# A change to a kernel

A Trainium2 kernel in raw Bass. Each change is traced through the code before it is run; then its result is given, and at the end why.

## The inputs

From the reference program:

~~~python
D_MODEL = 1024
BATCH = 1
SEQ = 256
DEPTH = 2
N_META = 16
ATT_BLOCK = 128
ATT_HEADS = 16
ATT_HEAD_DIM = 64
DN_HEADS = 8
DN_HEAD_DIM = 128
DN_CONV = 4
DN_CHUNK = 64
FFN_DIM = 2816
FFN_CONV = 3
N_ATTN_LAYERS = (DEPTH + 1) // 2
N_DN_LAYERS = DEPTH // 2
ATT_HD = ATT_HEADS * ATT_HEAD_DIM
DN_HD = DN_HEADS * DN_HEAD_DIM
ATT_IN = 4 * ATT_HD + ATT_HEADS
DN_IN = 4 * DN_HD + 2 * DN_HEADS
EPS = 1e-6
NEG = -1e30
N_A = DEPTH // 2
N_B = DEPTH - N_A
H_A = 16
NOPE_A = 64
ROPE_A = 32
V_A = 64
Q_LORA = 768
KV_LORA = 256
WIDTH_A = H_A * V_A
QBLOCK = 128
H_B = 16
HD_B = 64
WIDTH_B = H_B * HD_B
MOBA_BLOCK = 256
MOBA_TOPK = 3
QCHUNK = 8
THETA = 10000.0
LN_EPS = 1e-5
RMS_EPS = 1e-6
ALPHA = (2 * DEPTH) ** 0.25
BETA = (8 * DEPTH) ** (-0.25)
_drawn_inputs = setup_inputs
def setup_inputs(seed=0):
    out = dict(first_inputs(seed))
    for name, value in second_inputs(seed + 1).items():
        if name != "x":
            out[name + "_2"] = value
    return out
def setup_inputs(seed=0):
    import zlib
    import numpy as np
    out = dict(_drawn_inputs(seed))
    spreads = {}
    factors = {'mla_q_norm_2': 8.0, 'mla_kv_norm_2': 8.0}
    for name, (base, spread) in spreads.items():
        noise = np.random.default_rng([zlib.crc32(name.encode()), seed]).standard_normal(out[name].shape)
        drawn = base * np.exp(spread * noise) if base else spread * noise
        out[name] = __import__('jax').numpy.asarray(drawn.astype(out[name].dtype))
    for name, factor in factors.items():
        out[name] = (out[name] * factor).astype(out[name].dtype)
    return out
~~~

## The kernel

This version passes the check below. Parts that the changes do not touch are left out, as marked.

~~~python
from contextlib import ExitStack
import numpy as np
import concourse.bass as bass
from concourse import mybir
F32 = mybir.dt.float32
F32R = mybir.dt.float32r
ALU = mybir.AluOpType
ACT = mybir.ActivationFunctionType
AX = mybir.AxisListType.X
P = 128
D = 1024
KT = D // P
META = 16
# ... lines 14 to 19 left out
DNH = 8
C = 96
NC = 3
TP = C * NC
PAD = TP - T
# ... lines 25 to 34 left out
def tables():
    t = {}
    t["ident"] = np.eye(P)
    t["ones"] = np.ones((P, P))
    t["head_ones"] = np.kron(np.eye(2), np.ones((64, 64)))
    sel = np.zeros((P, P))
    sel[32:40] = sel[96:104] = 1.0
    t["sum_gc"] = sel
    sel = np.zeros((P, C))
    sel[0:8] = sel[64:72] = 1.0
    t["sum_beta"] = sel
# ... lines 46 to 86 left out
    plain, cos, sin = np.ones((64, SEQ)), np.cos(angles(32))[0:32], np.sin(angles(32))[0:32]
# ... lines 88 to 90 left out
def table_columns():
    at, where = 0, {}
    for name, a in tables().items():
        where[name] = (a.shape[0], at, a.shape[1])
        at += a.shape[1]
# ... lines 96 to 113 left out
KIND = {name: kind for name, kind, _ in STREAM}
UNITS = {name: n for name, _, n in STREAM}
# ... lines 116 to 126 left out
        before = self.base + self.n
# ... lines 128 to 135 left out
def build(nc, x, table, params, w, out):
# ... lines 137 to 142 left out
    ctx = ExitStack()
    with ctx:
        def sb(name, shape, rows=P):
            return ctx.enter_context(nc.sbuf_tensor(name, [rows, *shape], F32))
        def sem(name):
            return ctx.enter_context(nc.semaphore(name))
        bank = [ctx.enter_context(nc.psum_tensor(f"bank{i}", [P, 512], F32)) for i in range(8)]
        ARENA = 73600
        X_AT, O_AT = ARENA, ARENA + 2 * 4 * KT * T
        SLAB = O_AT + 2 * 4 * KT * T
        slab_at = (nc.sbuf_base + 63) // 64 * 64
        ctx.enter_context(nc.sbuf_tensor("slab", [P, SLAB // 4 + 16], F32))
        class Place:
            def __init__(self, at, end):
                self.at, self.end = at, end
            def __call__(self, name, shape, rows=P, dtype=F32):
                got = nc.alloc_sbuf_tensor_at(name, [rows, *shape], dtype, offset=slab_at + self.at)
                self.at += (4 * int(np.prod(shape)) + 31) // 32 * 32
                assert self.at <= self.end, (name, self.at, self.end)
                return got
        kept = tcol["mla_q"][1]
        tab = sb("tab", [kept])
        par = sb("par", [pw])
        raw = sb("raw", [4, CHUNK])
        w_hi = ctx.enter_context(nc.sbuf_tensor("w_hi", [P, 4, CHUNK], F32R))
        w_lo = ctx.enter_context(nc.sbuf_tensor("w_lo", [P, 4, CHUNK], F32R))
        h = sb("h", [KT, T])
        m = sb("m", [KT, T])
        put_x, put_o = Place(X_AT, O_AT), Place(O_AT, SLAB)
        x_hi, x_lo = put_x("x_hi", [KT, T], dtype=F32R), put_x("x_lo", [KT, T], dtype=F32R)
        o_hi, o_lo = put_o("o_hi", [KT, T], dtype=F32R), put_o("o_lo", [KT, T], dtype=F32R)
        x_op, o_op = (x_hi, x_lo), (o_hi, o_lo)
        sq = sb("sq", [SLOTS, T])
        root = sb("root", [T])
# ... lines 177 to 185 stand in the diff
        def pr(name):
            at, n = pcol[name]
            return par[:, at:at + n]
        ident, ones, head_ones = tb("ident"), tb("ones"), tb("head_ones")
        eps = {"rms": tb("rms_eps"), "ln": tb("ln_eps")}
        tokens_in = [sem("tokens_in_0"), sem("tokens_in_1")]
        prime_out = sb("prime_out", [1])
        primed = sem("primed")
        s_in, tables_in, mla_in = sem("s_in"), sem("tables_in"), sem("mla_in")
        early = tcol["rot64"][1]
        loaded = [sem(f"chunk{i}_loaded") for i in range(4)]
        hi_done, lo_done, chunk_used = sem("hi_done"), sem("lo_done"), sem("chunk_used")
        xt_ready, xh_ready, x_ready, ones_ready = sem("xt_ready"), sem("xh_ready"), sem("x_ready"), sem("ones_ready")
        act_step, dve_step, pool_step = sem("act_step"), sem("dve_step"), sem("pool_step")
        sq_ready, sq_used = sem("sq_ready"), sem("sq_used")
        sum_done, root_done = sem("sum_done"), sem("root_done")
        h_ready, m_ready = sem("h_ready"), sem("m_ready")
        z_ready = sem("z_ready")
# ... lines 204 to 220 left out
        SC = META + META + P + T
        rows_a = put("rows_a", [16, SC], P, F32R)
        c_2 = put("c_2", [SC])
# ... lines 224 to 247 left out
        rows_d = put("rows_d", [DNH, TP], dtype=F32R)
        put.at = 0
        d_in = put("d_in", [DNH, TP], C)
        stage_at = put.at
        q_st, k_st, v_st = put("q_st", [TP]), put("k_st", [TP]), put("v_st", [TP])
        e_row = put("e_row", [TP])
        t_dec, dec = put("t_dec", [TP], C), put("dec", [TP], C)
        at_1, at_2 = put("at_1", [TP], C), put("at_2", [TP], C)
        put.at = stage_at
        d_tr = put("d_tr", [DNH, TP], C)
        a_tr = put("a_tr", [DNH, TP], C)
        kn_all, qd_all = put("kn_all", [DNH, TP]), put("qd_all", [DNH, TP])
        qk_all = put("qk_all", [DNH, TP], C)
        vb_all = put("vb_all", [DNH, NC, P], C)
        bg = put("bg", [TP])
# ... lines 263 to 267 left out
        g_pad = put_o("g_pad", [TP], 64)
        sd_a, sd_b, sd_c = (put_o(n, [T], 64) for n in ("sd_a", "sd_b", "sd_c"))
        put_x.at = X_AT
        x_st = put_x("x_st", [4, TP], C)
# ... lines 272 to 277 left out
        dn = {n: sem("dn_" + n) for n in (
            "tap", "conv", "sq", "ssq", "root", "st", "v_st", "gate", "row", "vt", "vt_out", "kk", "kt",
            "kt_out", "beta", "dec_t", "dec", "erow", "a1", "a2", "at", "qk", "qd", "kcopy", "prep", "bg", "bgt",
            "pair", "clear", "x", "x_out", "dd", "d", "t", "d_in", "ks", "r", "u", "u_out", "o", "o_out", "s_up", "s_new",
            "osq", "osum", "oroot", "ohi", "olo", "oinv", "onorm", "ospread", "zero", "negexp", "bgt_out", "eg", "ot")}
        block = ctx.enter_context(nc.Block())
        out_names = [n for n, kind, _ in STREAM if kind in ("out", "down")]
# ... lines 285 to 289 left out
        def split_hi(act, name, u, q):
# ... lines 291 to 294 left out
            nc.scalar.activation(w_hi[:, q, 0:wd], raw[:, q, 0:wd], ACT.Copy).then_inc(hi_done, 1)
# ... lines 296 to 306 left out
        def product(dst, q, w0, src, k, cols, first, last, m_cols=P):
            c0, c1 = cols
            hi, lo = w_hi[:, q, w0:w0 + m_cols], w_lo[:, q, w0:w0 + m_cols]
            nc.tensor.matmul(dst, hi, src[0][:, k, c0:c1], start=first, stop=False)
            nc.tensor.matmul(dst, hi, src[1][:, k, c0:c1], start=False, stop=False)
            return nc.tensor.matmul(dst, lo, src[0][:, k, c0:c1], start=False, stop=last)
        @block.sync
        def _(sp):
# ... lines 315 to 348 left out
        sum_order = [n for n, _ in REDUCE[:10]] + ["mean1", "var1", "mean2", "var2"]
        sum_no = {n: i + 1 for i, n in enumerate(sum_order)}
        root_no = {n: i + 1 for i, (n, _) in enumerate(REDUCE)}
# ... lines 352 to 356 left out
        def sum_tile(pe, name, j, tiles, cols, static_j=None, where=7):
# ... lines 358 to 360 left out
            first = static_j is None and j == 0
            last = static_j is None and j == tiles - 1
            slot = sj % 2 if name in ("post0", "post1", "post2", "post3") else n % SLOTS
            mm = nc.tensor.matmul(bank[where][:, cols[0]:cols[1]], ones, sq[:, slot, cols[0]:cols[1]],
                                  start=first, stop=last)
# ... lines 366 to 369 left out
            nc.scalar.activation(prime_out[:], eps["rms"], ACT.Sqrt).then_inc(primed, 1)
        PRIMES = ["pre0", "post0", "post1", "post2", "post3", "lat_q", "var1", "var2"]
        def rms_root(act, name, count, cols, dst, where=7, e="rms"):
            act.wait_ge(sq_used, sq0[name] + dict(REDUCE)[name])
            nc.scalar.activation(dst[:, cols[0]:cols[1]], bank[where][:, cols[0]:cols[1]], ACT.Sqrt,
                                 bias=eps[e], scale=1.0 / count).then_inc(root_done, 1)
        def invert_root(dve, st, name, cols, src, dst):
            dve.wait_ge(root_done, root_no[name])
            st(nc.vector.reciprocal(dst[:, cols[0]:cols[1]], src[:, cols[0]:cols[1]]))
            st.settle()
        def pre_norm_act(act, name, cols, h_base, between=None):
            for j in range(KT):
                if h_base is None:
                    if j % (KT // 2) == 0:
                        act.wait_ge(tokens_in[j // (KT // 2)], 16)
                else:
                    act.wait_ge(h_ready, h_base + j + 1)
                square(act, h[:, j, cols[0]:cols[1]], name, j, cols)
            if between:
# ... lines 389 to 394 stand in the diff
        def x_split_act(act, src, cols, base, ready):
            for j in range(KT):
                act.wait_ge(ready[0], ready[1] + j + 1)
                nc.scalar.activation(x_hi[:, j, cols[0]:cols[1]], src[:, j, cols[0]:cols[1]], ACT.Copy).then_inc(xh_ready, 1)
        def x_split_dve(dve, src, cols, base, j):
            dve.wait_ge(xh_ready, base + j + 1)
            nc.vector.tensor_tensor(x_lo[:, j, cols[0]:cols[1]], src[:, j, cols[0]:cols[1]],
                                    x_hi[:, j, cols[0]:cols[1]].bitcast(F32), ALU.subtract).then_inc(x_ready, 1)
        def pre_norm_dve(dve, st, name, gain, cols):
            invert_root(dve, st, name, cols, root, rstd)
            base = KT * int(name[3])
            for j in range(KT + 1):
                if j < KT:
                    nc.vector.scalar_tensor_tensor(m[:, j, cols[0]:cols[1]], h[:, j, cols[0]:cols[1]], gain[:, j:j + 1],
                                                   rstd[:, cols[0]:cols[1]], ALU.mult, ALU.mult).then_inc(xt_ready, 1)
                if j:
                    x_split_dve(dve, m, cols, base, j - 1)
        def post_norm_dve(dve, st, name, gain, cols):
            invert_root(dve, st, name, cols, root, rstd)
# ... lines 414 to 425 left out
        def out_pe(pe, wname, norm, src, src_tiles, cols, first_wait, mean=False):
# ... lines 427 to 441 left out
            def add(j, static=None):
                if mean:
                    pe.wait_ge(z_ready, ZB[wname] + j + 1)
                    mm = nc.tensor.matmul(bank[7][:, c0:c1], ones, m[:, j, c0:c1], start=j == 0, stop=j == KT - 1)
# ... lines 446 to 480 left out
        def out_act(act, wname, norm, cols):
# ... lines 482 to 484 left out
            def tile(j, r):
# ... lines 486 to 488 left out
                nc.scalar.activation(m[:, j, c0:c1], bank[b_out + r][:, c0:c1], ACT.Copy).then_inc(m_ready, 1)
# ... lines 490 to 578 left out
        def pe_project(pe, f, p, aw):
# ... lines 580 to 586 left out
            def feature(s, dst, width=P, part=None):
                q, w0, op, t0, n = src[s]
                weights_here(pe, name, p, q)
                for k in part or range(n):
                    if s == "q" and isinstance(p, int) and p == 0:
                        aw(pe, k)
                    mm = product(dst, q, w0 + k * width, op, t0 + k, cols, k == 0, k == n - 1)
# ... lines 594 to 606 left out
            def sides():
# ... lines 608 to 616 left out
                else:
                    nc.tensor.matmul(bank[0][:, 0:n], tb("rot64"), q_raw[:, 0:n], start=True, stop=True).then_inc(q_side, 1)
                    pe.wait_ge(k_copied, copied)
                    nc.tensor.matmul(bank[1][:, 0:n], tb("rot64"), k_raw[:, 0:n], start=True, stop=True).then_inc(k_side, 1)
            def values():
# ... lines 622 to 627 left out
                for b, (b0, b1) in enumerate(blocks(f)):
                    dst = bank[2][:, b * P:(b + 1) * P]
                    for k in range(n):
                        hi, lo = (t_[:, t0 + k, b0:b0 + P] for t_ in op)
                        wk = slice(w0 + k * P, w0 + (k + 1) * P)
                        nc.tensor.matmul(dst, hi, w_hi[:, q, wk], start=k == 0, stop=False)
                        nc.tensor.matmul(dst, hi, w_lo[:, q, wk], start=False, stop=False)
                        mm = nc.tensor.matmul(dst, lo, w_hi[:, q, wk], start=False, stop=k == n - 1)
# ... lines 636 to 640 left out
                if KT - 1 in part:
                    mm.then_inc(chunk_used, 1)
            def turn_values():
                if f == 1:
                    return
                pe.wait_ge(vf_ready, p + 4 * f + 1)
                for b, (b0, b1) in enumerate(blocks(f)):
                    mm = nc.tensor.transpose(bank[2][0:b1 - b0, b * P:(b + 1) * P], v_f[:, b0 - c0:b1 - c0], ident)
                mm.then_inc(vt_done, 1)
            return queries, keys, sides, values, gates, turn_values
        def pe_scores(pe, f, p):
            g = p + 8 * f
            c0, c1 = span(f)
            pe.wait_ge(q_ready, g + 1)
            pe.wait_ge(k_ready, g + 1)
            wait(pe, o_taken, g)
            wait(pe, pt_taken, 2 * g)
            if f < 2:
                pe.wait_ge((rows_ready, kr_ready)[f], 1 if f == 1 or isinstance(p, int) and p == 0 else 2)
# ... lines 660 to 666 stand in the diff
                    r = slice(64 * hh, 64 * hh + 64)
                    if f == 1:
                        mm = nc.tensor.matmul(dst, q_h[:, hh * SEQ + q0 - c0:hh * SEQ + q1 - c0],
                                              (k_n, k_1)[hh][:, 0:n], start=True, stop=True)
                    else:
                        mm = nc.tensor.matmul(dst, q_n[r, q0 - c0:q0 - c0 + P], k_n[r, 0:n], start=f == 2, stop=f == 2 or b == len(part) - 1)
                    if b == len(part) - 1:
                        mm.then_inc(s_done, 1)
        def pe_transposes(pe, f, p):
            g = p + 8 * f
            sc = s_cols(f)
            for hh in range(2):
                pe.wait_ge(p_ready, 2 * g + hh + 1)
                dst = (bank[6], bank[4])[hh]
                if f == 0:
                    lay = [(1, META, META + P, 0), (2, META, META + P, P), (2, META + P, T, 2 * P)]
                else:
                    lay = [(0, 0, P, 0), (1, 0, P, P), (1, P, 2 * P, 2 * P)]
                for b, k0, k1, at in lay:
                    mm = nc.tensor.transpose(dst[0:P, at:at + P], p_e[0:P, hh, sc[b][0] + k0:sc[b][0] + k1], ident)
                if f == 0:
                    for b in (1, 2):
                        mm = nc.tensor.transpose(bank[7][0:META, 256 * hh + (b - 1) * P:256 * hh + b * P],
                                                 p_e[0:P, hh, sc[b][0]:sc[b][0] + META], ident)
                    mm = nc.tensor.transpose(dst[0:META, 384:384 + META], p_e[0:META, hh, 0:META], ident[0:META, 0:META])
                mm.then_inc(pt_done, 1)
        def pe_outputs(pe, f, p):
# ... lines 694 to 701 left out
            for i, (r, b, (d0, d1), at) in enumerate(part):
                for hh in range(2):
                    probs = pt0[:, hh, :] if at is None else pt[:, hh, at[0]:at[1]]
                    mm = nc.tensor.matmul(bank[5][64 * hh:64 * hh + 64, d0:d1], v_s[r, b, 64 * hh:64 * hh + 64], probs,
                                          start=i == 0, stop=i == len(part) - 1)
            mm.then_inc(o_done, 1)
        def attention_pe(pe, f):
# ... lines 709 to 713 left out
            def step(p):
                first = isinstance(p, int) and p == 0
                queries, keys, sides, values, gates, turn_values = pe_project(pe, f, p, aw)
                queries()
                if not first:
# ... lines 719 to 723 left out
                if f == 1:
                    gates(range(before))
                    if not first:
                        pe_transposes(pe, f, p - 1)
                else:
                    if not first:
# ... lines 730 to 733 left out
                if not first:
# ... lines 735 to 743 left out
        def small_pe(pe, name, dst, width):
            for q in range(4):
                weights_here(pe, name, 0, q)
                for t_ in range(2):
# ... lines 748 to 750 left out
                    mm = product(dst, q, t_ * width, x_op, k, (META, T) if name == "w_k_rope" else (0, T),
# ... lines 752 to 757 left out
        def attention_act(act, st, f):
            c0, c1 = span(f)
            n = c1 - c0
            def copy_q(p):
# ... lines 762 to 765 left out
                if f == 0:
                    st(nc.scalar.activation(q_raw[:, 0:n], bank[0][:, 0:n], ACT.Copy))
                    nc.scalar.activation(q_sq[:, 0:n], bank[0][:, 0:n], ACT.Square).then_inc(q_copied, 1)
                else:
                    nc.scalar.activation(q_raw[:, 0:n], bank[0][:, 0:n], ACT.Copy).then_inc(q_copied, 1)
            def copy_k(p):
                if f == 1:
# ... lines 773 to 775 left out
                    nc.scalar.activation(k_n[0:64, 0:n], bank[1][0:64, 0:n], ACT.Copy)
                    nc.scalar.activation(k_1[64:P, 0:n], bank[1][64:P, 0:n], ACT.Copy).then_inc(k_ready, 1)
                    return
                act.wait_ge(chunk_used, projected(f, p, "k"))
                if f == 0:
                    st(nc.scalar.activation(k_raw[:, 0:n], bank[1][:, 0:n], ACT.Copy))
                    nc.scalar.activation(k_sq[:, 0:n], bank[1][:, 0:n], ACT.Square).then_inc(k_copied, 1)
                else:
                    nc.scalar.activation(k_raw[:, 0:n], bank[1][:, 0:n], ACT.Copy).then_inc(k_copied, 1)
# ... lines 785 to 793 left out
            def exps(p):
                g = p + 8 * f
                for hh in range(2):
                    act.wait_ge(max_ready, 2 * g + hh + 1)
                    bl = list(enumerate(zip(blocks(f), s_cols(f))))
                    for b, ((q0, q1), (s0, s1)) in bl:
                        r = slice(0, q1 - q0)
                        ins = nc.scalar.activation(p_e[r, hh, s0:s1], s_m[r, hh, s0:s1], ACT.Exp, bias=mx[r, hh, b:b + 1],
                                                   scale=SCALE[f], accum_out=rs[r, hh, b:b + 1])
# ... lines 803 to 806 left out
            def pt_copies(p):
                g = p + 8 * f
                for hh in range(2):
                    act.wait_ge(pt_done, 2 * g + hh + 1)
                    src = (bank[6], bank[4])[hh]
                    if f == 0:
                        nc.scalar.activation(pt0[:, hh, 0:META], src[0:META, 384:384 + META], ACT.Copy)
                        if hh:
                            nc.scalar.activation(pt0[:, :, META:T], bank[7][0:META, :].rearrange("p (h t) -> p h t", h=2),
                                                 ACT.Copy)
                    nc.scalar.activation(pt[:, hh, :], src[:, 0:384], ACT.Copy).then_inc(pt_taken, 1)
            def value_rows(p):
                if f != 1:
                    act.wait_ge(chunk_used, projected(f, p, "v"))
                    nc.scalar.activation(v_f[:, 0:n], bank[2][:, 0:n], ACT.Copy).then_inc(vf_ready, 1)
            def value_copy(p):
# ... lines 823 to 829 left out
                if f == 0:
                    nc.scalar.activation(v_s[0:META, 0, :], bank[2][0:META, 0:P], ACT.Copy)
                    nc.scalar.activation(v_s[:, 1:3, :], bank[2][:, P:3 * P], ACT.Copy).then_inc(v_ready, 1)
                else:
                    nc.scalar.activation(v_s[:, 0:2, :], bank[2][:, 0:2 * P], ACT.Copy).then_inc(v_ready, 1)
# ... lines 835 to 873 left out
        def attention_dve(dve, st, f):
# ... lines 875 to 877 left out
            mask = tb("mask_a") if f == 0 else tb("mask_b")
            def maxima(p):
# ... lines 880 to 882 left out
                for hh in range(2):
                    dve.wait_ge(s_done, 2 * g + hh + 1)
                    src = bank[5 - hh]
                    if f == 0:
                        r = slice(0, META)
                        st(nc.vector.tensor_tensor(s_m[r, hh, 0:META], src[r, 0:META], mask[r, 0:META], ALU.add))
# ... lines 889 to 892 left out
                    nc.vector.tensor_tensor(s_m[:, hh, lo:hi], src[:, lo:hi], mask[:, lo:hi], ALU.add).then_inc(s_taken, 1)
                    dve.wait_ge(s_taken, 2 * g + hh + 1)
                    for b, ((q0, q1), (s0, s1)) in enumerate(zip(blocks(f), sc)):
                        r = slice(0, q1 - q0)
                        st(nc.vector.tensor_reduce(mx[r, hh, b:b + 1], s_m[r, hh, s0:s1], AX, ALU.max, negate=True))
                    st.settle()
                    nc.vector.tensor_scalar(mx[:, hh, :], mx[:, hh, :], SCALE[f], None, ALU.mult).then_inc(max_ready, 1)
            def norm(p, which):
                g = p + 8 * f
                raw, t_, dst, side, ready, bk = {
# ... lines 903 to 915 left out
                if f == 0:
# ... lines 917 to 920 left out
                    nc.vector.scalar_tensor_tensor(dst[:, 0:n], raw[:, 0:n], gain, t_sin[:, 0:n], ALU.mult,
# ... lines 922 to 924 left out
                cos, sin = tb("cos64"), tb("sin64")
                dve.wait_ge(side, p + 9)
                st(nc.vector.tensor_tensor(t_sin[rr, 0:n], src, sin, ALU.mult))
                st(nc.vector.tensor_tensor(dst[rr, 0:n], raw[rr, 0:n], cos, ALU.mult))
                st.settle()
                nc.vector.tensor_tensor(dst[rr, 0:n], dst[rr, 0:n], t_sin[rr, 0:n], ALU.add).then_inc(ready, 1)
            def norm_k(p):
                if f == 2:
                    dve.wait_ge(q_ready, p + 17)
                    dve.wait_ge(k_side, p + 9)
                    st(nc.vector.tensor_tensor(t_sin[:, 0:n], bank[1][:, 0:n], tb("sin64"), ALU.mult))
                    st(nc.vector.tensor_tensor(k_n[:, 0:n], k_raw[:, 0:n], tb("cos64"), ALU.mult))
# ... lines 937 to 940 left out
            def probs(p):
                g = p + 8 * f
                for hh in range(2):
                    dve.wait_ge(exp_done, 2 * g + hh + 1)
                    st(nc.vector.reciprocal(ri[:, hh, :], rs[:, hh, :]))
                    st.settle()
                    for b, ((q0, q1), (s0, s1)) in enumerate(zip(blocks(f), sc)):
                        r = slice(0, q1 - q0)
                        ins = nc.vector.tensor_scalar(p_e[r, hh, s0:s1], p_e[r, hh, s0:s1], ri[r, hh, b:b + 1], None, ALU.mult)
# ... lines 950 to 976 left out
            if f == 0:
# ... lines 978 to 987 left out
                full = slice(SC - T, SC)
                st(nc.vector.tensor_scalar(rows_a[0:16, 0, full], z, -8.0, None, ALU.mult))
                st.settle()
                st(nc.vector.tensor_copy(c_2[0:16, full], rows_a[0:16, 0, full].bitcast(F32)))
                st(nc.vector.tensor_tensor(c_2[32:48, full], sp_b[0:16], rows_a[0:16, 0, full].bitcast(F32), ALU.subtract))
                st.settle()
                st(nc.vector.tensor_copy(c_2[:, META:SC - T], c_2[:, SC - T:SC - T + META + P]))
                st(nc.vector.tensor_copy(c_2[:, 0:META], c_2[:, SC - T:SC - T + META]))
                st.settle()
                nc.vector.tensor_tensor(rows_a[:, 0:2, :], c_2[:].unsqueeze(1).to_broadcast([P, 2, SC]),
                                        tb("own_head_a")[:, 0:2].unsqueeze(2).to_broadcast([P, 2, SC]),
# ... lines 999 to 1051 left out
        def ffn_act(act, st, f):
            c0, c1 = ffn_span(f)
            o0 = 0 if f == 0 else META
            def taps(u, r):
                g = u * 2 + (r + FT * f)
                for half, y in ((0, g_y), (1, u_y)):
# ... lines 1058 to 1060 left out
                    nc.scalar.activation(y[:, r, o0:T], bank[2 * r + half][:, o0:T], ACT.Copy,
                                         scale=conv_w(f, u * 2 + r, half, 2)).then_inc(tap_ready, 1)
            def rest(u, r):
# ... lines 1064 to 1069 left out
                nc.scalar.activation(hid_op[0][:, u * 2 + r, o0:T], hid[:, r, o0:T], ACT.Copy).then_inc(hid_hi_ready, 1)
# ... lines 1071 to 1112 left out
                    g = u * 2 + (r + FT * f)
                    pool.wait_ge(gelu_done, g + 1)
                    if not (isinstance(u, int) and u == 0 and f == 0):
                        pool.wait_ge(hid_ready, g - 1)
                    nc.gpsimd.tensor_tensor(hid[:, r, o0:T], g_e[:, r, o0:T], u_y[:, r, o0:T], ALU.mult).then_inc(prod_ready, 1)
            unit(0)
            with pool.Fori(1, FT // 2) as u:
                unit(u)
        def dn_pe(pe):
            def feature(d, which):
                weights_here(pe, "w_dn", d, which)
                for k in range(KT):
                    mm = product(bank[which][:, 0:T], which, k * P, x_op, k, (0, T), k == 0, k == KT - 1)
                mm.then_inc(chunk_used, 1)
            def prepare(d):
                pe.wait_ge(dn["st"], 2 * d + 2)
                pe.wait_ge(dn["v_st"], d + 1)
                pe.wait_ge(rows_ready, 3)
                pe.wait_ge(dn["bgt_out"], 1)
# ... lines 1132 to 1138 stand in the diff
                for b, src in ((6, k_st), (7, q_st)):
                    for c in range(NC):
                        cc = slice(c * C, (c + 1) * C)
                        mm = nc.tensor.matmul(bank[b][0:C, cc], k_st[:, cc], src[:, cc], start=True, stop=True)
                mm.then_inc(dn["kk"], 1)
            def prepare_keys(d):
                pe.wait_ge(dn["vt_out"], 3 * d + 3)
                for c in range(NC):
                    mm = nc.tensor.transpose(bank[5][0:C, c * P:(c + 1) * P], k_st[:, c * C:(c + 1) * C], ident)
# ... lines 1148 to 1156 stand in the diff
                    else:
                        wait(pe, dn["conv"], 3 * d if not first else 0)
                    feature(d, which)
# ... lines 1160 to 1165 stand in the diff
                nc.tensor.matmul(bank[0][:, 0:T], ones, q_sq[:, 0:T], start=True, stop=True).then_inc(dn["ssq"], 1)
                pe.wait_ge(dn["conv"], 3 * d + 2)
                pe.wait_ge(dn["sq"], 2 * d + 2)
                nc.tensor.matmul(bank[1][:, 0:T], ones, k_sq[:, 0:T], start=True, stop=True).then_inc(dn["ssq"], 1)
                if not first:
                    prepare_keys(d - 1)
            small_pe(pe, "w_beta_a", bank[4][:, 0:T], 64)
            step(0)
            pe.wait_ge(dn["bg"], 2)
            for c in range(NC):
                mm = nc.tensor.transpose(bank[5][0:C, c * 64:(c + 1) * 64], bg[0:64, c * C:(c + 1) * C], ident[0:64, 0:64])
            mm.then_inc(dn["bgt"], 1)
# ... lines 1178 to 1185 stand in the diff
                pe.wait_ge(dn["d_in"], n - DNH + 1)
                wait(pe, dn["x_out"], n - DNH - 1)
                for c in range(NC):
                    cc = slice(c * C, (c + 1) * C)
                    mm = nc.tensor.matmul(bank[n % 2][0:C, cc], a_tr[:, n % DNH, cc], d_in[:, n % DNH, cc], start=True, stop=True)
                mm.then_inc(dn["x"], 1)
            def update(n):
                pe.wait_ge(dn["x_out"], n - DNH + 1)
                pe.wait_ge(dn["d"], n - 1)
                for c in range(NC):
                    cc = slice(c * C, (c + 1) * C)
                    mm = nc.tensor.matmul(bank[2 + n % 2][0:C, cc], x_slot(n)[:, cc], d_tr[:, n % DNH, cc], start=True, stop=True)
                mm.then_inc(dn["dd"], 1)
            def turn(n):
                pe.wait_ge(dn["d"], n + 1)
                wait(pe, dn["d_in"], n - 1)
                for c in range(NC):
                    cc = slice(c * C, (c + 1) * C)
# ... lines 1204 to 1213 left out
            def squares(hd):
# ... lines 1215 to 1217 left out
                nc.tensor.matmul(bank[6][0:DNH, 0:T], tb("row_of")[:, hd * DNH:(hd + 1) * DNH], sq[:, hd % 2, :],
                                 start=hd == 0, stop=hd == DNH - 1).then_inc(dn["osum"], 1)
            for c in range(NC):
# ... lines 1221 to 1239 left out
                def third(hd):
                    g = c * DNH + hd
                    pe.wait_ge(dn["u_out"], g + 1)
                    wait(pe, dn["o_out"], g - 1)
                    if c:
                        nc.tensor.matmul(bank[4 + hd % 2][:, 0:C], s_t[:, hd, :], qd_all[:, hd, cc], start=True, stop=False)
                    nc.tensor.matmul(bank[4 + hd % 2][:, 0:C], u_st[:, hd % 2, :], qk_all[:, hd, cc], start=c == 0,
                                     stop=True).then_inc(dn["o"], 1)
                    if c < NC - 1:
                        wait(pe, dn["s_new"], g - 1)
                        nc.tensor.matmul(bank[6 + hd % 2][:, 0:P], kd_all[:, hd, c, :], u_st[:, hd % 2, :], start=True,
                                         stop=True).then_inc(dn["s_up"], 1)
                for hd in range(DNH + (2 if c < NC - 1 else 4)):
                    if hd < DNH:
                        first_half(hd)
                    if 0 <= hd - 1 < DNH:
                        second_half(hd - 1)
                    if 0 <= hd - 2 < DNH:
# ... lines 1258 to 1263 stand in the diff
                nc.tensor.matmul(bank[4 + hd % 2][:, 0:T], tb("row_to")[:, hd * P:(hd + 1) * P], rstd[0:DNH, 0:T],
                                 start=True, stop=True).then_inc(dn["ospread"], 1)
            def o_wait(pe_, k):
                pe_.wait_ge(dn["olo"], k + 1)
            out_pe(pe, "w_dn_out", "post2", o_op, KT, (META - CONV_PAST, T), o_wait)
        def dn_conv_w(d, which, tap):
            cw = pr("dn_conv").rearrange("p (h a t) -> p h a t", h=DNH, a=3)
            return cw[:, d, which, tap:tap + 1]
        def dn_act(act, st):
            bb = slice(32, 40)
            small_splits(act, split_hi, "w_beta_a")
            act.wait_ge(chunk_used, chunk("w_beta_a", 0, 3) + 1)
            act.wait_ge(dn["zero"], 1)
            nc.scalar.activation(bg[0:8, PAD:TP], bank[4][0:8, 0:T], ACT.Sigmoid).then_inc(dn["bg"], 1)
            act.wait_ge(z_known, 2)
            st(nc.scalar.activation(sd_a[bb], sd_c[bb], ACT.Abs))
            st.settle()
            st(nc.scalar.activation(sd_b[bb], sd_a[bb], ACT.Exp, scale=-1.0))
            nc.scalar.activation(neg_a[bb], pr("a_log")[bb], ACT.Exp).then_inc(dn["negexp"], 1)
            st.settle()
            nc.scalar.activation(sd_a[bb], sd_b[bb], ACT.Ln, bias=ones[bb, 0:1]).then_inc(ln_done, 1)
            def tap(d, which, y):
                act.wait_ge(chunk_used, chunk("w_dn", d, which) + 1)
                nc.scalar.activation(y[:, 0:T], bank[which][:, 0:T], ACT.Copy, scale=dn_conv_w(d, which, 3)).then_inc(dn["tap"], 1)
            def silu_sq(d, which, y, s):
                act.wait_ge(dn["conv"], 3 * d + which + 1)
# ... lines 1290 to 1292 left out
            def main(d):
                first = isinstance(d, int) and d == 0
                wait(act, dn["st"], 2 * d if not first else 0)
# ... lines 1296 to 1301 left out
            def value(d):
                act.wait_ge(dn["conv"], 3 * d + 3)
                if not (isinstance(d, int) and d == 0):
                    act.wait_ge(dn["vt"], d)
                nc.scalar.activation(v_st[:, PAD:TP], v_y[:, 0:T], ACT.Silu).then_inc(dn["v_st"], 1)
# ... lines 1307 to 1313 left out
            def prep_values(d):
                act.wait_ge(dn["vt"], d + 1)
                for c in range(NC):
                    nc.scalar.activation(vb_all[:, d, c, :], bank[5][0:C, c * P:(c + 1) * P], ACT.Copy,
                                         scale=bg_t[:, c, bass.ds(d, 1)]).then_inc(dn["vt_out"], 1)
            def prep_decays(d):
# ... lines 1320 to 1322 left out
                nc.scalar.activation(e_row[:], bank[4][:, 0:TP], ACT.Exp).then_inc(dn["erow"], 1)
                nc.scalar.activation(dec[:], t_dec[:], ACT.Exp).then_inc(dn["dec"], 1)
                act.wait_ge(dn["erow"], d + 1)
                st(nc.scalar.activation(g_last[:, d, :], e_row[:].rearrange("p (c t) -> p c t", c=NC)[:, :, C - 1],
                                        ACT.Copy))
            def prep_keys(d):
                act.wait_ge(dn["kt"], d + 1)
                act.wait_ge(dn["dec"], d + 1)
                for c in range(NC):
                    nc.scalar.activation(kd_all[:, d, c, :], bank[5][0:C, c * P:(c + 1) * P], ACT.Copy,
# ... lines 1333 to 1343 left out
            nc.scalar.activation(bg_t[:], bank[5][0:C, 0:NC * 64], ACT.Copy).then_inc(dn["bgt_out"], 1)
# ... lines 1345 to 1365 left out
            for n in range((LEVELS - 1) * DNH):
                act.wait_ge(dn["t"], n + 1)
                src, dst = by_chunk(bank[4 + n % 2][0:C, 0:TP]), by_chunk(d_in[:, n % DNH, :])
                if n >= DNH:
                    src, dst = lower(src, n // DNH), lower(dst, n // DNH)
                nc.scalar.activation(dst, src, ACT.Copy).then_inc(dn["d_in"], 1)
            for c in range(NC):
                for hd in range(DNH + (1 if c < NC - 1 else 2)):
                    if hd < DNH:
# ... lines 1375 to 1379 left out
                        nc.scalar.activation(u_st[:, hd % 2, :], bank[2 + hd % 2][0:C, 0:P], ACT.Copy).then_inc(dn["u_out"], 1)
                    if 1 <= hd <= DNH:
                        g = c * DNH + hd - 1
                        act.wait_ge(dn["o"], g + 1)
                        nc.scalar.activation(o_raw[:, hd - 1, c * C:(c + 1) * C], bank[4 + (hd - 1) % 2][:, 0:C],
                                             ACT.Copy).then_inc(dn["o_out"], 1)
                    if c == NC - 1 and hd >= 2:
                        act.wait_ge(dn["o_out"], 2 * DNH + hd - 1)
                        wait(act, dn["osum"], hd - 3)
                        nc.scalar.activation(sq[:, hd % 2, :], o_raw[:, hd - 2, PAD:TP], ACT.Square).then_inc(dn["osq"], 1)
# ... lines 1390 to 1392 left out
            for hd in range(DNH):
                act.wait_ge(dn["ot"], hd + 1)
                nc.scalar.activation(o_hi[:, hd, :], o_gate[:, hd, :], ACT.Copy).then_inc(dn["ohi"], 1)
            out_act(act, "w_dn_out", "post2", (META - CONV_PAST, T))
        def dn_dve(dve, st):
# ... lines 1398 to 1408 left out
            st(nc.vector.tensor_scalar(g_pad[bb, PAD:TP], sd_c[bb], neg_a[bb], None, ALU.mult))
# ... lines 1410 to 1414 left out
            def conv(d, which, y):
                dve.wait_ge(dn["tap"], 3 * d + which + 1)
                for back in (1, 2, 3):
# ... lines 1418 to 1422 left out
                    else:
                        ins.then_inc(dn["conv"], 1)
            def norms(d):
                for which, (y, s, dst, scale) in enumerate(((q_y, q_sq, q_st, P ** -0.5), (k_y, k_sq, k_st, 1.0))):
# ... lines 1427 to 1434 left out
                    nc.vector.scalar_tensor_tensor(dst[:, PAD:TP], y[:, 0:T], scale, t_sin[:, 0:T], ALU.mult,
                                                   ALU.mult).then_inc(dn["st"], 1)
            def prep_decays(d):
                dve.wait_ge(dn["row"], d + 1)
                wait(dve, dn["dec"], d)
                for c in range(NC):
                    cc = slice(c * C, (c + 1) * C)
                    nc.vector.scalar_tensor_tensor(t_dec[:, cc], bank[4][0:C, cc], bg_t[:, c, bass.ds(d + 32, 1)], tb("later"),
                                                   ALU.subtract, ALU.add).then_inc(dn["dec_t"], 1)
            def prep(d):
# ... lines 1445 to 1449 left out
                nc.vector.tensor_tensor(at_1[:], bank[6][0:C, 0:TP], dec[:], ALU.mult).then_inc(dn["a1"], 1)
                nc.vector.tensor_tensor(qk_all[:, d, :], bank[7][0:C, 0:TP], dec[:], ALU.mult).then_inc(dn["qk"], 1)
                dve.wait_ge(dn["a2"], d + 1)
                dve.wait_ge(dn["beta"], d + 1)
                nc.vector.tensor_tensor(a_tr[:, d, :], at_2[:], bank[4][0:C, 0:TP], ALU.mult).then_inc(dn["at"], 1)
            def convs(d):
                conv(d, 0, q_y)
                conv(d, 1, k_y)
                if not (isinstance(d, int) and d == 0):
                    split_lo(dve, "w_dn", d, 3)
                conv(d, 2, v_y)
# ... lines 1461 to 1468 left out
            st(nc.vector.tensor_copy(rows_d[0:64, 0, :], bg[0:64]))
            st.settle()
            nc.vector.tensor_tensor(bg[64:128], bg[0:64], rows_d[0:64, 0, :].bitcast(F32), ALU.subtract).then_inc(bg_split, 1)
            dve.wait_ge(bg_split, 1)
            dve.wait_ge(dn["bgt"], 1)
            st(nc.vector.tensor_copy(bg[0:64], rows_d[0:64, 0, :].bitcast(F32)))
            st.settle()
            nc.vector.tensor_tensor(rows_d[:], bg[:].unsqueeze(1).to_broadcast([P, DNH, TP]),
                                    tb("own_head").unsqueeze(2).to_broadcast([P, DNH, TP]), ALU.mult).then_inc(rows_ready, 1)
# ... lines 1478 to 1495 left out
            for n in range(DNH):
                dve.wait_ge(dn["pair"], n + 1)
                nc.vector.tensor_tensor(by_chunk(d_tr[:, n, :]), tb("ident_c").unsqueeze(1).to_broadcast([C, NC, C]),
                                        by_chunk(x_st[:, n % 4, :]), ALU.subtract).then_inc(dn["d"], 1)
            for n in range(DNH, LEVELS * DNH + 1):
                if n < LEVELS * DNH:
# ... lines 1502 to 1505 left out
                    masks = tb("levels")[:, (lv - 1) * C:lv * C].unsqueeze(1).to_broadcast([C, NC, C])
                    nc.vector.tensor_tensor(lower(by_chunk(x_slot(n)), lv), lower(by_chunk(bank[n % 2][0:C, 0:TP]), lv),
                                            lower(masks, lv), ALU.mult).then_inc(dn["x_out"], 1)
                if n > DNH:
                    k, lv = n - 1, (n - 1) // DNH
                    dve.wait_ge(dn["dd"], k - DNH + 1)
                    nc.vector.tensor_tensor(upper(by_chunk(d_tr[:, k % DNH, :]), lv), upper(by_chunk(d_tr[:, k % DNH, :]), lv),
                                            upper(by_chunk(bank[2 + k % 2][0:C, 0:TP]), lv), ALU.subtract).then_inc(dn["d"], 1)
# ... lines 1514 to 1535 left out
            for hd in range(DNH + 2):
                if hd < DNH:
                    dve.wait_ge(dn["ospread"], hd + 1)
                    nc.vector.scalar_tensor_tensor(o_raw[:, hd, PAD:TP], o_raw[:, hd, PAD:TP], pr("o_gain"),
                                                   bank[4 + hd % 2][:, 0:T], ALU.mult, ALU.mult).then_inc(dn["onorm"], 1)
                if 0 <= hd - 1 < DNH:
                    dve.wait_ge(dn["onorm"], hd)
                    nc.vector.tensor_tensor(o_gate[:, hd - 1, :], o_raw[:, hd - 1, PAD:TP], o_gate[:, hd - 1, :],
# ... lines 1544 to 1562 left out
        def dn_pool(pool):
            def step(d):
                pool.wait_ge(dn["a1"], d + 1)
                wait(pool, dn["at"], d)
                nc.gpsimd.tensor_tensor(by_chunk(at_2[:]), by_chunk(at_1[:]), tb("strict").unsqueeze(1).to_broadcast([C, NC, C]),
# ... lines 1568 to 1572 left out
            for n in range(DNH):
# ... lines 1574 to 1576 left out
                nc.gpsimd.tensor_tensor(by_chunk(x_st[:, n % 4, :]), by_chunk(a_tr[:, n, :]),
                                        tb("pairs").unsqueeze(1).to_broadcast([C, NC, C]), ALU.mult).then_inc(dn["pair"], 1)
# ... lines 1579 to 1584 left out
        def latent_pe(pe):
# ... lines 1586 to 1600 left out
            nc.tensor.matmul(bank[5][:, c0:c1], tb("rot32"), kr_raw[:], start=True, stop=True).then_inc(kr_rot, 1)
# ... lines 1602 to 1607 left out
        def latent_act(act, st):
# ... lines 1609 to 1611 left out
            def tile(j):
                act.wait_ge(chunk_used, out_tile_done("w_latent", j))
                nc.scalar.activation(m[:, j, c0:c1], bank[j % 2][:, c0:c1], ACT.Copy).then_inc(z_lat, 1)
# ... lines 1615 to 1617 left out
            def high(j):
                act.wait_ge(lat_t, j + 1)
                nc.scalar.activation(lat_op[0][:, j, c0:c1], m[:, j, c0:c1], ACT.Copy).then_inc(lat_hi_ready, 1)
# ... lines 1621 to 1630 left out
            nc.scalar.activation(kr_raw[:], bank[5][:, c0:c1], ACT.Copy).then_inc(kr_seen, 1)
# ... lines 1632 to 1634 left out
        def latent_dve(dve, st):
# ... lines 1636 to 1656 left out
            for j in range(QL, KT):
                scaled(j)
            small_splits(dve, split_lo, "w_k_rope")
            for j in range(QL, KT):
                low(j)
            dve.wait_ge(kr_seen, 1)
            st(nc.vector.tensor_tensor(kr_cos[:], kr_raw[:], tb("cos32"), ALU.mult))
            dve.wait_ge(kr_rot, 1)
            st(nc.vector.tensor_tensor(kr_sin[:], bank[5][:, c0:c1], tb("sin32"), ALU.mult))
            st.settle()
            st(nc.vector.tensor_tensor(k_n[64:P, 0:SEQ], kr_cos[64:P], kr_sin[64:P], ALU.add))
            nc.vector.tensor_tensor(k_1[0:64], kr_cos[0:64], kr_sin[0:64], ALU.add).then_inc(kr_ready, 1)
        gains = {"pre0": pr("mix_pre")[:, 0:KT], "post0": pr("mix_post")[:, 0:KT],
                 "pre1": pr("ffn_pre")[:, 0:KT], "post1": pr("ffn_post")[:, 0:KT],
                 "pre2": pr("mix_pre")[:, KT:], "post2": pr("mix_post")[:, KT:],
                 "pre3": pr("ffn_pre")[:, KT:], "post3": pr("ffn_post")[:, KT:]}
        FULL, TAIL, LAST = (0, T), (META - CONV_PAST, T), (META, T)
        @block.tensor
        def _(pe):
# ... lines 1676 to 1695 stand in the diff
        @block.scalar
        def _(act):
# ... lines 1698 to 1706 stand in the diff
            pre_norm_act(act, "pre0", FULL, None, constants_and_first_weight)
            small_splits(act, split_hi, "w_forget")
            act.wait_ge(chunk_used, chunk("w_forget", 0, 3) + 1)
            nc.scalar.activation(sp_c[0:16], bank[7][0:16, 0:T], ACT.Identity, bias=pr("b_forget")[0:16]).then_inc(z_known, 1)
            act.wait_ge(z_known, 1)
            st(nc.scalar.activation(sp_a[0:16], sp_c[0:16], ACT.Abs))
            st.settle()
            st(nc.scalar.activation(sp_b[0:16], sp_a[0:16], ACT.Exp, scale=-1.0))
            st.settle()
            nc.scalar.activation(sp_a[0:16], sp_b[0:16], ACT.Ln, bias=ones[0:16, 0:1]).then_inc(ln_done, 1)
            attention_act(act, st, 0)
            out_act(act, "w_attn_out", "post0", FULL)
            pre_norm_act(act, "pre1", FULL, 0)
            ffn_act(act, st, 0)
            pre_norm_act(act, "pre2", FULL, 8)
            dn_act(act, st)
            pre_norm_act(act, "pre3", TAIL, 16)
            ffn_act(act, st, 1)
# ... lines 1725 to 1730 left out
        def _(dve):
# ... lines 1732 to 1769 left out
        def _(pool):
            pool.wait_ge(rows_ready, 1)
            nc.gpsimd.tensor_tensor(rows_a[:, 2:16, :], c_2[:].unsqueeze(1).to_broadcast([P, 14, SC]),
                                    tb("own_head_a")[:, 2:16].unsqueeze(2).to_broadcast([P, 14, SC]),
# ... lines 1774 to 1783 left out
def lay_out(inp):
    f32 = np.float32
    def cols(wm, c0, n):
        b = wm[:, c0:c0 + n]
        return b.reshape(b.shape[0] // P, P, n).transpose(1, 0, 2).reshape(P, -1)
# ... lines 1789 to 1807 left out
    def gather(wm_, parts):
        return cols(np.concatenate([wm_[:, c:c + n] for c, n in parts], 1), 0, sum(n for _, n in parts))
# ... lines 1810 to 1823 left out
    def put(name, a, r0=0):
        at, n = where[name]
        a = a.reshape(a.shape[0], -1)
        assert a.shape[1] == n, (name, a.shape, n)
        par[r0:r0 + a.shape[0], at:at + n] = a
# ... lines 1829 to 1852 left out
def kernel(**inputs):
# ... lines 1854 to 1865 left out
    aps = {k: nc.dram_tensor(k, v.shape, F32, kind="ExternalInput").ap() for k, v in arrays.items()}
# ... lines 1867 to 1871 left out
~~~

## The check

Each version is built for the chip and then run in the instruction-level simulator with its race detector on. The run must end, and the outputs must be finite and agree with the reference within bounds. A version can fail by a data race, a semaphore race, a deadlock, NaN or inf, wrong values, a read of memory that it has not written, or a refusal by the build. The simulator fills memory that was never written with NaN and refuses most reads of bytes that still belong to an earlier tile.

## Change 1, to the kernel above

~~~diff
--- before.py
+++ after.py
@@ -177,9 +177,8 @@
         rstd = sb("rstd", [T])
         root2 = sb("root2", [T])
         rstd2 = sb("rstd2", [T])
-        ones_r = ctx.enter_context(nc.sbuf_tensor("ones_r", [P, P], F32R))
-        sum_gc_r = ctx.enter_context(nc.sbuf_tensor("sum_gc_r", [P, P], F32R))
-        sum_beta_r = ctx.enter_context(nc.sbuf_tensor("sum_beta_r", [P, C], F32R))
+        fixed_r = ctx.enter_context(nc.sbuf_tensor("fixed_r", [P, 2 * P + C], F32R))
+        ones_r, sum_gc_r, sum_beta_r = fixed_r[:, 0:P], fixed_r[:, P:2 * P], fixed_r[:, 2 * P:2 * P + C]
         def tb(name):
             rows, at, n = tcol[name]
             return tab[0:rows, at:at + n]
@@ -389,6 +388,10 @@
                 between()
             rms_root(act, name, D, cols, root)
             x_split_act(act, m, cols, KT * int(name[3]), (xt_ready, KT * int(name[3])))
+        def keep_clock(count, dst):
+            n = min(dst.shape[1], 2 * P + C)
+            for _ in range(count):
+                nc.tensor.matmul(dst[:, 0:n], fixed_r[:, 0:P], fixed_r[:, 0:n], start=True, stop=True)
         def sums_pe(pe, name, tiles, cols, where=7):
             for j in range(tiles):
                 sum_tile(pe, name, j, tiles, cols, where=where)
@@ -660,7 +663,7 @@
             part = list(zip(blocks(f), s_cols(f)))
             if f == 0:
                 for hh in range(2):
-                    nc.tensor.matmul(bank[5 - hh][:, 0:SC], ones_r[:], rows_a[:, p * 2 + hh, :], start=True, stop=False)
+                    nc.tensor.matmul(bank[5 - hh][:, 0:SC], ones_r, rows_a[:, p * 2 + hh, :], start=True, stop=False)
             for b, ((q0, q1), (s0, s1)) in enumerate(part):
                 for hh in range(2):
                     dst, n = bank[5 - hh][:, s0:s1], s1 - s0
@@ -1132,7 +1135,7 @@
                 wait(pe, dn["kt_out"], 3 * d)
                 wait(pe, dn["at"], d)
                 wait(pe, dn["qk"], d)
-                nc.tensor.matmul(bank[4][:, 0:TP], sum_gc_r[:], rows_d[:, d, :], start=True, stop=True).then_inc(dn["row"], 1)
+                nc.tensor.matmul(bank[4][:, 0:TP], sum_gc_r, rows_d[:, d, :], start=True, stop=True).then_inc(dn["row"], 1)
                 for c in range(NC):
                     mm = nc.tensor.transpose(bank[5][0:C, c * P:(c + 1) * P], v_st[:, c * C:(c + 1) * C], ident)
                 mm.then_inc(dn["vt"], 1)
@@ -1148,9 +1151,11 @@
                 mm.then_inc(dn["kt"], 1)
                 pe.wait_ge(dn["erow"], d + 1)
                 pe.wait_ge(dn["dec_t"], 3 * d + 3)
-                nc.tensor.matmul(bank[4][0:C, 0:TP], sum_beta_r[:], rows_d[:, d, :], start=True, stop=True).then_inc(dn["beta"], 1)
+                nc.tensor.matmul(bank[4][0:C, 0:TP], sum_beta_r, rows_d[:, d, :], start=True, stop=True).then_inc(dn["beta"], 1)
             def step(d):
                 first = isinstance(d, int) and d == 0
+                if not first:
+                    keep_clock(8, bank[3][:, 288:512])
                 for which, b in ((0, 0), (1, 1), (2, 2)):
                     if which < 2:
                         wait(pe, dn["root"], 2 * d + which - 1 if not first else 0)
@@ -1160,6 +1165,7 @@
                 if not first:
                     prepare(d - 1)
                     pe.wait_ge(dn["gate"], d)
+                    keep_clock(12, bank[3][:, 288:512])
                 feature(d, 3)
                 pe.wait_ge(dn["conv"], 3 * d + 1)
                 pe.wait_ge(dn["sq"], 2 * d + 1)
@@ -1178,8 +1184,10 @@
             step(1)
             with pe.Fori(2, DNH) as d:
                 step(d)
+            keep_clock(42, bank[3][:, 288:512])
             prepare(DNH - 1)
             prepare_keys(DNH - 1)
+            keep_clock(20, bank[3][:, 288:512])
             pe.wait_ge(dn["gate"], DNH)
             pe.wait_ge(dn["kt_out"], NC * DNH)
             def x_of(n):
@@ -1258,6 +1266,7 @@
                         third(hd - 2)
                     if c == NC - 1 and hd >= 4:
                         squares(hd - 4)
+            keep_clock(20, bank[3][:, 288:512])
             pe.wait_ge(dn["oinv"], 1)
             for hd in range(DNH):
                 wait(pe, dn["onorm"], hd - 1)
@@ -1676,20 +1685,30 @@
             pe.wait_ge(s_in, 32)
             sums_pe(pe, "pre0", KT, FULL)
             pe.wait_ge(ones_ready, 3)
+            keep_clock(14, bank[6][:])
             small_pe(pe, "w_forget", bank[7][:, 0:T], 16)
             attention_pe(pe, 0)
             out_pe(pe, "w_attn_out", "post0", o_op, KT, FULL, lambda e, k: e.wait_ge(o_ready, k + 1))
+            keep_clock(28, bank[6][:])
             sums_pe(pe, "pre1", KT, FULL)
+            keep_clock(20, bank[6][:])
             ffn_pe(pe, 0)
+            keep_clock(24, bank[6][:])
             sums_pe(pe, "pre2", KT, FULL)
+            keep_clock(20, bank[6][:])
             pe.wait_ge(tables_in, 16)
             dn_pe(pe)
+            keep_clock(28, bank[6][:])
             sums_pe(pe, "pre3", KT, TAIL)
+            keep_clock(20, bank[6][:])
             ffn_pe(pe, 1)
+            keep_clock(30, bank[6][:])
             latent_pe(pe)
             attention_pe(pe, 1)
             out_pe(pe, "w_mla_out", None, o_op, KT, LAST, lambda e, k: e.wait_ge(o_ready, 8 + k + 1), mean=True)
+            keep_clock(12, bank[6][:])
             sums_pe(pe, "var1", KT, LAST)
+            keep_clock(22, bank[6][:])
             attention_pe(pe, 2)
             out_pe(pe, "w_moba_out", None, o_op, KT, LAST, lambda e, k: e.wait_ge(o_ready, 16 + k + 1), mean=True)
             sums_pe(pe, "var2", KT, LAST)
@@ -1698,9 +1717,9 @@
             st = Steps(act, act_step)
             def constants_and_first_weight():
                 act.wait_ge(s_in, 32)
-                nc.scalar.activation(ones_r[:], ones, ACT.Copy).then_inc(ones_ready, 1)
-                nc.scalar.activation(sum_gc_r[:], tb("sum_gc"), ACT.Copy).then_inc(ones_ready, 1)
-                nc.scalar.activation(sum_beta_r[:], tb("sum_beta"), ACT.Copy).then_inc(ones_ready, 1)
+                nc.scalar.activation(ones_r, ones, ACT.Copy).then_inc(ones_ready, 1)
+                nc.scalar.activation(sum_gc_r, tb("sum_gc"), ACT.Copy).then_inc(ones_ready, 1)
+                nc.scalar.activation(sum_beta_r, tb("sum_beta"), ACT.Copy).then_inc(ones_ready, 1)
                 prime(act, "pre0")
                 for q in range(4):
                     split_hi(act, "w_forget", 0, q)
~~~

### Trace

1. Hunks in order.
   - Allocation: `ones_r`, `sum_gc_r`, `sum_beta_r` become column slices of one F32R tensor `fixed_r` of 2·128+96 = 352 columns.
   - New helper `keep_clock(count, dst)`: `count` matmuls, `fixed_r[:, 0:P]` against `fixed_r[:, 0:n]`, into `dst[:, 0:n]`, with no wait and no increment.
   - `pe_scores`, `prepare`, `prepare_keys`: `[:]` dropped from the three names.
   - `step(d)`: 8 matmuls into `bank[3][:, 288:512]` at the top when not first, and 12 after the wait on `dn["gate"]`.
   - After the loop: 42 before `prepare(DNH - 1)` and 20 after `prepare_keys(DNH - 1)`, in bank 3.
   - After the chunk scan: 20 in bank 3.
   - Main PE block: twelve calls into `bank[6][:]`.
   - ACT: the three copies write the slices.

2. Allocation. The old bytes per partition are (128+128+96)·4 = 1408, and the new are 352·4 = 1408, so space does not grow. The slices start at 0, 512 and 1024 bytes, all multiples of 4. The slices are access patterns already, so dropping `[:]` matches their use as operands.

3. Are all 352 columns written before the first read? ACT writes 0:128, 128:256 and 256:352, each with `.then_inc(ones_ready, 1)`. PE executes `pe.wait_ge(ones_ready, 3)` immediately before `keep_clock(14, bank[6][:])`. All later calls follow it on PE, and no printed line rewrites the tensor. That closes the read of `fixed_r`.

4. Operand shapes. For bank 6, n = min(512, 352) = 352. For bank 3, n = min(224, 352) = 224, at columns 288 to 511. Both fit one 2 KiB bank and both are under 512. The stationary operand is 128 by 128, the output is fp32 on 128 partitions, and both operands are F32R as in the existing `ones_r` by `rows_a` product. Nothing illegal shows.

5. Does `start=True` hurt a live accumulation? The Trainium skill's PSUM page states that the first matmul's flag clears written bits over the whole bank in the quadrants written, without clearing data. Bank 3 in `step` is filled by `feature(d, 3)`, whose eight k-steps finish in one uninterrupted group before the next `keep_clock`. The `squares` accumulation is in bank 6, and the call after it targets bank 3. The calls around `sums_pe` target bank 6 while the sums accumulate in bank 7 by default. No open group is cut.

6. Bank 6 readers. At the first call nothing has used it. After attention, the earlier ACT read is `pt_copies`, `nc.scalar.activation(pt[:, hh, :], src[:, 0:384], ...)`. The probabilities it makes feed `pe_outputs`, then `out_pe` waits `o_ready`, so those reads are upstream. In `ffn_act` the printed taps read `bank[2 * r + half]`, banks 0 to 3. In `dn_pe`, `pe.wait_ge(dn["oinv"], 1)` precedes the spread, so the `osum` read has gone. `out_act` reads `bank[b_out + r]`, and the value of `b_out` is in left-out lines. No fault can be asserted in bank 6 from the printed code.

7. Bank 3 readers in `step`. `feature(d, which)` writes `bank[which][:, 0:T]`, so `feature(d, 3)` fills bank 3 columns 0 to 271 (T = 16+256). The passing code guards the next overwrite of that bank with `pe.wait_ge(dn["gate"], d)`, placed immediately before `feature(d, 3)`. That count means the bank 3 results of trips 0 to d−1 have been taken. The consumer itself is in left-out lines, but this wait marks when the bank becomes free.
   - The 12-matmul call comes after that wait: bank 3 is drained there.
   - The 8-matmul call stands at the top of `step(d)`, before `prepare(d - 1)` and before the `gate` wait.

8. Does some earlier PE wait cover the top-of-step call? Trip 0 into trip 1 is the clearest.
   - PE issues `feature(0, 3)`, then waits `conv` 1, `sq` 1, `conv` 2 and `sq` 2, issuing the two `ssq` matmuls. `prepare_keys` is skipped because trip 0 is first.
   - PE then executes `pe.wait_ge(dn["bg"], 2)`, makes three transposes into bank 5, and calls `step(1)`.
   - `conv` 1 and 2 and `sq` 1 and 2 concern q and k from banks 0 and 1. `bg` concerns the beta and decay rows.
   - None of these semaphores shows the read of bank 3 finished, and the wait on `gate` ≥ 1 stands later in `step(1)`.
   So eight writes to bank 3 may run while the gate result of trip 0 is being read.

9. Does choosing columns 288:512 remove the hazard? The bytes are disjoint from 0:272, so the values survive. The PSUM page, however, says that an engine reading and TensorE writing the same bank and quadrant at once collide even at disjoint columns, with an error and wrong data, and that the guard must be by bank and quadrant. The matmul writes all 128 partitions, so every quadrant is shared with a full-height gate read. The column choice does not separate them.

10. Middle trip, d = 4. Before `step(4)`, PE ended `step(3)` with `prepare_keys(2)`, which waits `vt_out` 9, `erow` 3 and `dec_t` 9. These relate to head 2. Whether ACT places the gate of head 3 ahead of them lies in left-out lines. Trip 1 does not depend on that.

11. After the loop, `keep_clock(42, ...)` also precedes `pe.wait_ge(dn["gate"], DNH)`, so the gate of head 7 raises the same question. The later 20 follow `prepare_keys(7)` and again precede that wait. The 20 after the scan follow `third`, whose `wait_ge(dn["u_out"], g + 1)` covers the last ACT read of bank 3, so that call closes.

12. Deadlock and counts. `keep_clock` has no increment and no wait, so no semaphore count moves. No wait is removed. The three-count `ones_ready` is unchanged.

13. Weighing. Operands, initialisation, space and semaphores close. What remains is bank 3: PE writes at the top of `step(1)` with no printed wait on the gate reader, in the same bank and quadrants but other columns. Two things would save it: a race check that compares only bytes, or an ordering through unseen ACT lines. The more likely first failure is a PSUM bank conflict in the delta-net projection, with a pass if only overlapping bytes count.

Verdict before the run: it fails with a data race (chance of passing: 42 in 100).

### Result

The version failed with a data race.

~~~text
PsumBankConflict: PSUM bank conflict (core 0): Activation READ(bank3) and the earlier PE WRITE(bank3) both use PSUM bank 3, partitions 0-31, and nothing orders them: the earlier instruction is PE instruction #3095 and engine Activation is only synchronized with PE instructions through #3084.
Prior Instruction I-2296 :  PE Matmult out=[dt.float32@bank3_set+288:[[512, 128], [1, 224]]] in=[dt.float32r@fixed_r_set:[[352, 128], [1, 224]], dt.float32r@fixed_r_set:[[352, 128], [1, 128]]] start_tensor_calc=True stop_tensor_calc=True tile_size=(128, 128) tile_position=(0, 0) 
Current Instruction I-7055 : ACT Activation wait:S[chunk_used]>=128 out=[dt.float32@m_set:[[2176, 128], [1, 272]]] in=[dt.float32@bank3_set:[[512, 128], [1, 272]], 0, 1, 0] func=ActivationFunctionType.Silu  update:S[dn_gate]++1
~~~

## Trying a fix

Step 8 found it: PE #3095, writing `bank3` from column 288, is a call ahead of `step(1)`'s `gate` wait; the Silu raising `dn_gate` reads that bank, synchronized only through #3084. Step 11's 42 calls share it. A repair needs a drained bank: bank 0 after `root`.

~~~diff
--- before.py
+++ after.py
@@ -1156,5 +1156,6 @@
                 first = isinstance(d, int) and d == 0
                 if not first:
-                    keep_clock(8, bank[3][:, 288:512])
+                    pe.wait_ge(dn["root"], 2 * d - 1)
+                    keep_clock(8, bank[0][:, 288:512])
                 for which, b in ((0, 0), (1, 1), (2, 2)):
                     if which < 2:
@@ -1185,8 +1186,9 @@
             with pe.Fori(2, DNH) as d:
                 step(d)
-            keep_clock(42, bank[3][:, 288:512])
+            pe.wait_ge(dn["root"], 2 * DNH - 1)
+            keep_clock(42, bank[0][:, 288:512])
             prepare(DNH - 1)
             prepare_keys(DNH - 1)
-            keep_clock(20, bank[3][:, 288:512])
+            keep_clock(20, bank[0][:, 288:512])
             pe.wait_ge(dn["gate"], DNH)
             pe.wait_ge(dn["kt_out"], NC * DNH)
~~~

The `root` count 2d−1 is what `feature(d, 0)` already waits for before it overwrites bank 0, so the added wait only comes slightly earlier on PE. After the loop, `prepare(7)` needs `st` 16, which already implies `root` 15, so no deadlock should arise. The other bank 3 calls follow `gate` or `u_out`. The remaining risk is a bank 6 call later in the program, whose left-out readers may be unordered. Chance of passing: 80 in 100.

The patched version passed the check.

The run confirms that the two waits on `root` and the use of bank 0 order every pair the check met; the patched version was not run on a chip. The patch cures the fault. It keeps all the calls and gives up only the start of the 8 and the 42 before `root` is reached. Placing them after the `gate` waits would be another repair. No run tested the after-loop hunks alone, so their need is unproven. The message names neither the call nor the trip: that PE #3095 belongs to `step(1)` is an inference, and the patch moves both the 8 and the 42 calls.

## Why change 1 failed

The deciding rule is on the Trainium skill's PSUM page: two engines on one bank and 32-partition quadrant need an order, even at disjoint columns. Before the change, PE wrote bank 3 in `step` only through `feature(d, 3)`, after the `gate` wait in every trip but the first.

A chip would be harmed if the two overlapped in time: the page measured TensorE writes against ScalarE reads as `PSUM_COLLISION` with wrong read data (this kernel not run on a chip).

The trace in hindsight. The forecast was right. Steps 8 and 9 decided it. Step 1 is false in "twelve calls into `bank[6][:]`": the diff adds ten (14, 28, 20, 24, 20, 28, 20, 30, 12, 22). Step 13 left open "a race check that compares only bytes"; the message settles that the check works by bank and partitions. It also shows the consumer hidden in left-out lines, an ACT Silu over 272 columns. Steps 10 and 11 rested on left-out ACT order; the one report does not name the 42 or the first 20 calls of step 11, and the patched version has both in bank 0. The 20 after the scan stay in bank 3 there and pass, as step 11 expected. Step 6 left bank 6 partly open on `b_out`; the passing run reports no fault there.

To carry over. When filler matmuls are added to a PSUM bank, check that they are ordered against every access that another engine makes to the same bank and quadrant; unused columns of the same bank and quadrant give no protection.
